# A change to a kernel

A Trainium2 kernel in Tile. Each change is traced through the code before it is run; then its result is given, and at the end why.

## The inputs

From the reference program:

~~~python
D_MODEL = 1024
BATCH = 1
SEQ = 1024
DEPTH = 1
N_MEM = 256
D_MIX = D_MODEL
ML_HEADS = 4
ML_DH = D_MIX // 2 // ML_HEADS
ML_W = ML_HEADS * ML_DH
ML_CHUNK = 64
CONV_W = 4
FX_HEADS = 8
FX_DH = (D_MIX - ML_W) // FX_HEADS
FX_W = FX_HEADS * FX_DH
Q_BLOCK = 128
X_HEADS = 4
X_DH = D_MODEL // X_HEADS
D_FF = 4 * D_MODEL
EPS = 1e-6
IN_SIZES = (2 * ML_W, ML_W, ML_W, ML_HEADS, ML_HEADS, FX_W, FX_W, FX_W, FX_HEADS)
IN_COLS = 4 * ML_W + 2 * ML_HEADS + 3 * FX_W + FX_HEADS
kernel_name = "hymba_mlstm_fox_hybrid"
_drawn_inputs = setup_inputs
def setup_inputs(seed: int = 0) -> dict:
    key = jax.random.key(seed)
    ks = jax.random.split(key, 24)
    f32 = jnp.float32
    def w(k, shape, fan_in):
        return jax.random.normal(k, shape, f32) * (fan_in ** -0.5)
    def gain(k, shape):
        return 1.0 + 0.1 * jax.random.normal(k, shape, f32)
    def small(k, shape):
        return 0.01 * jax.random.normal(k, shape, f32)
    return {
        "x": jax.random.normal(ks[0], (BATCH, SEQ, D_MODEL), f32),
        "mem": jax.random.normal(ks[1], (BATCH, N_MEM, D_MODEL), f32),
        "ln1": gain(ks[2], (DEPTH, D_MODEL)),
        "w_in": w(ks[3], (DEPTH, D_MODEL, IN_COLS), D_MODEL),
        "ml_conv_w": w(ks[4], (DEPTH, CONV_W, 2 * ML_W), CONV_W),
        "ml_conv_b": small(ks[5], (DEPTH, 2 * ML_W)),
        "ml_b_i": small(ks[6], (DEPTH, ML_HEADS)),
        "ml_b_f": 3.0 + 0.1 * jax.random.normal(ks[7], (DEPTH, ML_HEADS), f32),
        "ml_norm": gain(ks[8], (DEPTH, ML_W)),
        "fx_b_f": 3.0 + 0.1 * jax.random.normal(ks[9], (DEPTH, FX_HEADS), f32),
        "w_out": w(ks[10], (DEPTH, D_MIX, D_MODEL), D_MIX),
        "ln_x": gain(ks[11], (DEPTH, D_MODEL)),
        "ln_mem": gain(ks[12], (DEPTH, D_MODEL)),
        "w_xq": w(ks[13], (DEPTH, D_MODEL, D_MODEL), D_MODEL),
        "w_xkv": w(ks[14], (DEPTH, D_MODEL, 2 * D_MODEL), D_MODEL),
        "w_xo": w(ks[15], (DEPTH, D_MODEL, D_MODEL), D_MODEL),
        "ln2": gain(ks[16], (DEPTH, D_MODEL)),
        "w_ff1": w(ks[17], (DEPTH, D_MODEL, D_FF), D_MODEL),
        "w_ff2": w(ks[18], (DEPTH, D_FF, D_MODEL), D_FF),
        "ln_f": gain(ks[19], (D_MODEL,)),
    }
def setup_inputs(seed=0):
    import zlib
    import numpy as np
    out = dict(_drawn_inputs(seed))
    spreads = {}
    factors = {'ml_conv_b': 8.0,
     'ml_b_i': 64.0,
     'ml_b_f': 30.192,
     'fx_b_f': 31.696,
     'ln_x': 5.23,
     'ln_mem': 3.704}
    for name, (base, spread) in spreads.items():
        noise = np.random.default_rng([zlib.crc32(name.encode()), seed]).standard_normal(out[name].shape)
        drawn = base * np.exp(spread * noise) if base else spread * noise
        out[name] = __import__('jax').numpy.asarray(drawn.astype(out[name].dtype))
    for name, factor in factors.items():
        out[name] = (out[name] * factor).astype(out[name].dtype)
    return out
~~~

## The kernel

This version passes the check below. Lines that stand in the diff are not repeated here, as marked.

~~~python
from contextlib import ExitStack
import numpy as np
import concourse.bass as bass
import concourse.tile as tile
from concourse import mybir
from concourse._compat import with_exitstack
F32 = mybir.dt.float32
F32R = mybir.dt.float32r
AF = mybir.ActivationFunctionType
ALU = mybir.AluOpType
PSUM = bass.MemoryType.PSUM
DRAM = bass.MemoryType.DRAM
P = 128
T = 1024
TH = 512
D = 1024
KT = D // P
NM = 256
MLH = 4
FXH = 8
FXD = 64
XH = 4
DFF = 4096
EPS = 1e-6
BIG = 1e30
def log1p_poly(degree=11):
    n = 400
    t = np.cos(np.pi * (np.arange(n) + 0.5) / n)
    x = (t + 1) / 2
    c = np.polynomial.chebyshev.Chebyshev.fit(x, np.log1p(x) / x, degree - 1, domain=[0, 1])
    return [float(v) for v in c.convert(kind=np.polynomial.Polynomial).coef[::-1]]
@with_exitstack
def hybrid_layer(ctx: ExitStack, tc: tile.TileContext, a: dict, out: bass.AP):
    nc = tc.nc
    v, s, g = nc.vector, nc.scalar, nc.gpsimd
    pool = ctx.enter_context(tc.tile_pool(name="sb", bufs=1))
    psum = ctx.enter_context(tc.tile_pool(name="ps", bufs=1, space=PSUM))
    dram = ctx.enter_context(tc.tile_pool(name="dr", bufs=1, space=DRAM))
    count = [0]
    def name(tag):
        count[0] += 1
        return f"{tag}_{count[0]}"
    def sb(tag, shape, bufs, dt=F32):
# ... lines 44 to 61 stand in the diff
    ones = const("ones", [P, P])
# ... lines 63 to 70 stand in the diff
            s.activation(hi, src, AF.Copy)
            v.tensor_tensor(out=lo, in0=src, in1=hi.bitcast(F32), op=ALU.subtract)
        else:
# ... lines 74 to 83 stand in the diff
        nc.tensor.matmul(ps, w[1], x[0], start=first, stop=False)
        nc.tensor.matmul(ps, w[0], x[1], start=False, stop=False)
        nc.tensor.matmul(ps, w[0], x[0], start=False, stop=last)
# ... lines 87 to 99 stand in the diff
        v.tensor_tensor(out=out_, in0=y, in1=t, op=ALU.mult)
    def spread(ps, cols, n):
        for t in range(n):
            nc.tensor.matmul(ps[:, t * P : (t + 1) * P], cols[:, t : t + 1].broadcast_to([P, P]), ident, start=True, stop=True)
    def sum_cols(ps, src, n):
# ... lines 105 to 120 stand in the diff
        return rb
# ... lines 122 to 128 stand in the diff
        wv = both(w, lambda t: t.rearrange("p (k c) -> p k c", k=kn))
        for half, n in order or [(hf, n) for n in range(tiles) for hf in range(2)]:
            ps = mm()
            for k in range(kn):
                mm3(ps, both(wv, lambda t: t[:, k, n * P : (n + 1) * P]), both(x[half], lambda t: t[:, k]), k == 0, k == kn - 1)
            yield n, half, ps
    VEC = {}
    at = 0
# ... lines 137 to 156 stand in the diff
        split(wg[:, :, dst : dst + n_], wg[:, :, dst + 32 : dst + 32 + n_], wg_raw[:, :, src])
    lf = w4((GW, T))
    ii = w4((GW, T))
    for hf in range(2):
        ps = mm()
        for k in range(KT):
            for p_ in (1, 0):
# ... lines 164 to 170 stand in the diff
    s.activation(e, lf, AF.Abs)
    s.activation(e, e, AF.Exp, scale=-1.0)
    poly = log1p_poly()
    q = w4((GW, T))
    v.tensor_scalar(out=q, in0=e, scalar1=poly[0], scalar2=poly[1], op0=ALU.mult, op1=ALU.add)
    v.tensor_tensor(out=q, in0=q, in1=e, op=ALU.mult)
    for c in poly[2:]:
        v.scalar_tensor_tensor(out=q, in0=q, scalar=c, in1=e, op0=ALU.add, op1=ALU.mult)
    v.scalar_tensor_tensor(out=lf, in0=lf, scalar=0.0, in1=q, op0=ALU.min, op1=ALU.subtract)
    on = w4((GW, T))
    g.memset(on, 1.0)
    cum = e
    v.tensor_tensor_scan(out=cum, data0=on, data1=lf, initial=0.0, op0=ALU.mult, op1=ALU.add)
    rel = q
    v.tensor_tensor(out=rel, in0=ii, in1=cum, op=ALU.subtract)
    run = ii
    v.tensor_tensor_scan(out=run[0:MLH], data0=rel[0:MLH], data1=rel[0:MLH], initial=0.0, op0=ALU.max, op1=ALU.max)
    top = lf
    v.tensor_tensor(out=top[0:MLH], in0=cum[0:MLH], in1=run[0:MLH], op=ALU.add)
    neg = on
    v.tensor_scalar(out=neg[0:MLH], in0=run[0:MLH], scalar1=-1.0, scalar2=None, op0=ALU.mult)
    rows = dram.tile([16, T], F32, name="rows")
# ... lines 193 to 224 stand in the diff
            v.scalar_tensor_tensor(out=y, in0=z[:, j : j + T], scalar=vec[:, cw + j : cw + j + 1], in1=y, op0=ALU.mult, op1=ALU.add)
        t = z[:, 0:T]
        s.activation(t, y, AF.Tanh, scale=0.5)
        v.scalar_tensor_tensor(out=y, in0=t, scalar=1.0, in1=y, op0=ALU.add, op1=ALU.mult)
# ... lines 229 to 246 stand in the diff
                c0 = min(d0 * P, 256)
# ... lines 248 to 267 stand in the diff
            sum_cols(ps[:, 4:8], sq, 4)
            s.activation(dens[:, 4 * hf : 4 * hf + 4], ps[:, 0:4], AF.Abs)
# ... lines 270 to 276 stand in the diff
        rsqrt_cols(fac, sqs, 1.0 / P, 8)
        v.tensor_tensor(out=fac, in0=fac, in1=rd, op=ALU.mult)
        for hf in range(2):
            fb = sc()
            spread(fb, fac[:, 4 * hf : 4 * hf + 4], 4)
# ... lines 282 to 288 stand in the diff
    fqk = dram.tile([2, 2, 4, P, T], F32, name="fqk")
# ... lines 290 to 336 stand in the diff
                pw = wid // npc
                mx = []
                for b in range(npc):
                    sp = sc()
                    cols = slice(b * pw, b * pw + max(pw, 256))
# ... lines 342 to 444 stand in the diff
        norm_split(x1[hf], VEC["ln_x"], hi, lo)
        h2.append((hi, lo))
    kx, vx = [], []
    for i in range(4):
        t = w4((P, 4, NM), F32R)
        load(t.bitcast(F32), kxd[i])
        kx.append(t)
    for i in range(4):
# ... lines 453 to 502 stand in the diff
        norm_split(x2[hf], VEC["ln2"], hi, lo)
# ... lines 504 to 527 stand in the diff
        ff_down(b, us)
# ... lines 529 to 535 stand in the diff
    f = lambda n: np.asarray(i[n])
    fm = lambda x: np.ascontiguousarray(x.T.reshape(8, 128, -1).transpose(1, 0, 2))
    vc = lambda x: x.reshape(-1, 128).T
    w_in = f("w_in")[0]
    o = np.cumsum([0, 1024, 512, 512, 4, 4, 512, 512, 512, 8])
# ... lines 541 to 546 stand in the diff
        + [f("ml_conv_w")[0].reshape(4, 8, 128).transpose(2, 1, 0).reshape(128, 32)]
        + [vc(f("ml_conv_b")[0]), vc(f("ml_norm")[0]), pad(f("ml_b_i")[0]), pad(np.concatenate([f("ml_b_f")[0], f("fx_b_f")[0]]))],
        axis=1,
    )
    xkv = f("w_xkv")[0]
    return {
        "x": fm(f("x")[0]),
        "mem": fm(f("mem")[0]),
# ... lines 555 to 563 stand in the diff
        "w_xo": stat(f("w_xo")[0]),
        "w_ff1": stat(f("w_ff1")[0]),
        "w_ff2": np.stack([stat(f("w_ff2")[0][512 * b : 512 * b + 512], 256) for b in range(8)]),
    }
def kernel(**inputs):
    import concourse.bacc as _bacc
    from concourse.bass_utils import run_bass_kernel_spmd as _run
    arrays = _layout(inputs)
# ... lines 572 to 578 stand in the diff
    return np.ascontiguousarray(y.transpose(2, 1, 0)).reshape(1, T, D)
~~~

## The check

Each version is built for the chip and then run in the instruction-level simulator with its race detector on. The run must end, and the outputs must be finite and agree with the reference within bounds. A version can fail by a data race, a semaphore race, a deadlock, NaN or inf, wrong values, a read of memory that it has not written, or a refusal by the build. The simulator fills memory that was never written with NaN and refuses most reads of bytes that still belong to an earlier tile. Tile gives a tile its slot at its first write; tiles of one tag take their slots in the order in which the code first writes them, while other ready work may be reordered; a deadlock over slots is found when the kernel is built. The race detector takes semaphore waits and drains, with what follows from them, as order. Queue order serves between TensorE's matmuls and transposes, except in the row-tile case below; on another engine it does not order a compute instruction's write after an earlier compute instruction's read, whatever the distance. It also counts as data races, when nothing orders them, two engines on one PSUM bank and 32-partition quadrant, reads included; two matmuls from different row tiles of one tiling mode into one bank and quadrant; and two Pool instructions in which different Q7 cores both read or both write the same 16 partitions, the cores being counted from each operand's start partition. A wait on an engine's compute instruction covers its earlier compute instructions. Most reads of SBUF or PSUM bytes last written under another tensor's name are refused, padding included.

## Change 1, to the kernel above

~~~diff
--- before.py
+++ after.py
@@ -44,18 +44,24 @@
         return pool.tile(shape, dt, tag=tag, name=name(tag), bufs=bufs)
     def act(dt=F32R):
         return sb("act", [P, 8, TH], 6, dt)
+    BUFS = dict(a=2, b=2, c=2, d=2, e=2, f=2, g=1, p=2)
     def w4(shape=(P, 1024), dt=F32):
-        return sb("w4", list(shape), 9, dt)
-    def w2(shape=(P, 512), dt=F32):
-        return sb("w2", list(shape), 8, dt)
-    def col(n=1):
-        return sb("col", [P, 8], 16)[:, :n]
+        t = sb("w4", [P, 1024], 9, dt)[: shape[0]]
+        return t.rearrange("p (a b) -> p a b", b=shape[2]) if len(shape) == 3 else t
+    def z4():
+        return sb("z4", [P, T + 3], 2)
+    def w2(tag, n=512, dt=F32, p=P):
+        return sb("r_" + tag, [P, 512], BUFS[tag], dt)[:p, :n]
+    def col(tag, n=1, bufs=3):
+        return sb("c_" + tag, [P, 8], bufs)[:, :n]
     def sc():
-        return psum.tile([P, 512], F32, tag="sc", name=name("sc"), bufs=4)
+        return psum.tile([P, 512], F32, tag="sc", name=name("sc"), bufs=3)
     def tp():
         return psum.tile([P, 512], F32, tag="tp", name=name("tp"), bufs=2)
     def mm():
         return psum.tile([P, 512], F32, tag="mm", name=name("mm"), bufs=2)
+    def ov_():
+        return psum.tile([P, 512], F32, tag="ov", name=name("ov"), bufs=1)
     def const(n, shape, dt=F32):
         return pool.tile(shape, dt, tag=n, name=n, bufs=1)
     load = nc.sync.dma_start
@@ -63,8 +69,8 @@
     g.memset(ones, 1.0)
     ident = const("ident", [P, P])
     g.affine_select(out=ident, in_=ones, pattern=[[-1, P]], compare_op=ALU.is_equal, fill=0.0, base=0, channel_multiplier=1)
-    eps = const("eps", [P, 1])
-    g.memset(eps, EPS)
+    half = const("half", [P, 8])
+    g.memset(half, -0.5)
     vec = const("vec", [P, a["vec"].shape[1]])
     def split(hi, lo, src, scale=None):
         if scale is None:
@@ -74,10 +80,10 @@
             s.activation(hi, src, AF.Copy, scale=scale)
             v.scalar_tensor_tensor(out=lo, in0=src, scalar=scale, in1=hi.bitcast(F32), op0=ALU.mult, op1=ALU.subtract)
     def weights(src):
-        raw = sb("wr", [P, 1024], 3)
+        raw = sb("wr", [P, 1024], 2)
         load(raw, src)
-        hi = sb("wh", [P, 1024], 4, F32R)
-        lo = sb("wl", [P, 1024], 4, F32R)
+        hi = sb("wh", [P, 1024], 3, F32R)
+        lo = sb("wl", [P, 1024], 3, F32R)
         split(hi, lo, raw)
         return hi, lo
     def mm3(ps, w, x, first, last):
@@ -87,13 +93,11 @@
     def both(pair, f):
         return f(pair[0]), f(pair[1])
     def rsqrt_cols(out_, sums, scale, n):
-        var = col(n)
+        var = col("var", n)
         v.tensor_scalar(out=var, in0=sums, scalar1=scale, scalar2=EPS, op0=ALU.mult, op1=ALU.add)
-        root = col(n)
-        s.activation(root, var, AF.Sqrt)
-        y = col(n)
-        v.reciprocal(y, root)
-        t = col(n)
+        y = col("y", n)
+        g.tensor_tensor(out=y, in0=var, in1=half[:, :n], op=ALU.pow)
+        t = col("t", n)
         v.tensor_tensor(out=t, in0=y, in1=y, op=ALU.mult)
         v.tensor_tensor(out=t, in0=t, in1=var, op=ALU.mult)
         v.tensor_scalar(out=t, in0=t, scalar1=-0.5, scalar2=1.5, op0=ALU.mult, op1=ALU.add)
@@ -105,16 +109,16 @@
         for t in range(n):
             nc.tensor.matmul(ps[:, t : t + 1], src[:, t * P : (t + 1) * P], ones[:, 0:1], start=True, stop=True)
     def norm_spread(x, n=TH):
-        acc = w2((P, n))
+        acc = w2("b", n)
         for k in range(KT):
-            sq = acc if k == 0 else w2((P, n))
+            sq = acc if k == 0 else w2("c", n)
             s.activation(sq, x[:, k], AF.Square)
             if k:
                 v.tensor_tensor(out=acc, in0=sq, in1=acc, op=ALU.add)
         nt = n // P
         ps = tp()
         sum_cols(ps, acc, nt)
-        r = col(nt)
+        r = col("r", nt)
         rsqrt_cols(r, ps[:, :nt], 1.0 / D, nt)
         rb = tp()
         spread(rb, r, nt)
@@ -122,7 +126,7 @@
     def norm_split(x, gain, hi, lo, n=TH):
         rb = norm_spread(x, n)
         for k in range(KT):
-            h = w2((P, n))
+            h = w2("f", n)
             v.scalar_tensor_tensor(out=h, in0=x[:, k], scalar=vec[:, gain + k : gain + k + 1], in1=rb[:, :n], op0=ALU.mult, op1=ALU.mult)
             split(hi[:, k], lo[:, k], h)
     def proj(w, x, tiles, kn=KT, order=None):
@@ -137,20 +141,55 @@
     for n_, w_ in (("ln1", 8), ("ln_x", 8), ("ln_mem", 8), ("ln2", 8), ("ln_f", 8), ("conv_w", 32), ("conv_b", 8), ("ml_norm", 4), ("b_i", 1), ("b_f", 1)):
         VEC[n_] = at
         at += w_
+    load(vec, a["vec"])
+    kxd = dram.tile([4, P, 4, NM], F32, name="kxd")
+    vxd = dram.tile([4, P, 1024], F32, name="vxd")
+    def mem_norm():
+        xm = act(F32).rearrange("p a b -> p (a b)")[:, : KT * NM].rearrange("p (k c) -> p k c", k=KT)
+        load(xm, a["mem"])
+        hm = act().rearrange("p a b -> p (a b)").rearrange("p (e k c) -> p e k c", e=2, k=KT)
+        norm_split(xm, VEC["ln_mem"], hm[:, 0], hm[:, 1], NM)
+        return hm
+    def mem_keys(hm, n):
+        w = both(weights(a["w_xk"][n]), lambda t: t.rearrange("p (k c) -> p k c", k=KT))
+        ps = mm()
+        for k in range(KT):
+            mm3(ps[:, :NM], both(w, lambda t: t[:, k]), (hm[:, 0, k], hm[:, 1, k]), k == 0, k == KT - 1)
+        hi, lo = w2("p", NM, F32R), w2("p", NM, F32R)
+        split(hi, lo, ps[:, :NM])
+        load(kxd[n // 4, :, n % 4], hi.bitcast(F32))
+        load(kxd[2 + n // 4, :, n % 4], lo.bitcast(F32))
+    def mem_values(hm, c):
+        pss = [mm(), mm()]
+        for i in range(4):
+            w = both(weights(a["w_xv"][c, i]), lambda t: t.rearrange("p (k c) -> p k c", k=2))
+            for t in range(2):
+                for k in range(2 * i, 2 * i + 2):
+                    x = (hm[:, 0, k, t * P : (t + 1) * P], hm[:, 1, k, t * P : (t + 1) * P])
+                    mm3(pss[t], x, both(w, lambda z: z[:, k % 2]), k == 0, k == KT - 1)
+        for t in range(2):
+            ps = pss[t]
+            hi, lo = w2("p", dt=F32R), w2("p", dt=F32R)
+            split(hi, lo, ps)
+            load(vxd[t, :, c * 512 : (c + 1) * 512], hi.bitcast(F32))
+            load(vxd[2 + t, :, c * 512 : (c + 1) * 512], lo.bitcast(F32))
+    hm = mem_norm()
     xs = [act(F32), act(F32)]
     h = [(act(), act()), (act(), act())]
     for k in range(KT):
         load(xs[0][:, k], a["x"][:, k, 0:TH])
-        if k == 0:
-            load(vec, a["vec"])
     for k in range(0, KT, 4):
         load(xs[1][:, k : k + 4], a["x"][:, k : k + 4, TH:])
     for hf in range(2):
         norm_split(xs[hf], VEC["ln1"], *h[hf])
+    for n in range(8):
+        mem_keys(hm, n)
+    for n in range(2):
+        mem_values(hm, n)
     GW = 12
     wg_raw = const("wg_raw", [P, KT, 16])
     load(wg_raw, a["w_gate"])
-    wg = const("wg", [P, KT, P], F32R)
+    wg = w4((P, KT, P), F32R)
     g.memset(wg.bitcast(F32), 0.0)
     for src, dst in ((slice(0, 4), 0), (slice(4, 16), 64)):
         n_ = src.stop - src.start
@@ -164,7 +203,7 @@
                 nc.tensor.matmul(ps, wg[:, k], h[hf][p_][:, k], start=k == 0 and p_ == 1, stop=k == KT - 1 and p_ == 0)
         sl = slice(hf * TH, hf * TH + TH)
         for dst, q, b in ((ii, 0, "b_i"), (lf, 64, "b_f")):
-            t = w2((GW, TH))
+            t = w2("g", TH, p=GW)
             s.activation(t, ps[q + 32 : q + 32 + GW], AF.Copy)
             v.scalar_tensor_tensor(out=dst[:, sl], in0=ps[q : q + GW], scalar=vec[0:GW, VEC[b] : VEC[b] + 1], in1=t, op0=ALU.add, op1=ALU.add)
     e = w4((GW, T))
@@ -193,32 +232,34 @@
     load(rows[0:12, :], rel)
     load(rows[12:16, :], neg[0:MLH])
     gcol = const("gcol", [P, 8, GW])
+    ncol = const("ncol", [P, 8, FXH])
     emc = const("emc", [P, 8, MLH])
     tps = tp()
     for j in range(8):
         nc.tensor.transpose(tps[:, j * GW : (j + 1) * GW], rel[:, j * P : (j + 1) * P], ident[:GW, :GW])
     v.tensor_copy(gcol.rearrange("p a b -> p (a b)"), tps[:, : 8 * GW])
+    v.tensor_scalar(out=ncol, in0=gcol[:, :, MLH:], scalar1=-1.0, scalar2=None, op0=ALU.mult)
     tps = tp()
     for j in range(8):
         nc.tensor.transpose(tps[:, j * MLH : (j + 1) * MLH], top[0:MLH, j * P : (j + 1) * P], ident[:MLH, :MLH])
     s.activation(emc.rearrange("p a b -> p (a b)"), tps[:, : 8 * MLH], AF.Exp, scale=-1.0)
     def token_major(w_src, sink):
-        ws = [weights(w_src[c]) for c in range(4)]
-        ws = [both(w, lambda t: t.rearrange("p (k c) -> p k c", k=2)) for w in ws]
-        for t in range(8):
-            hf, tt = divmod(t, 4)
-            ps = mm()
-            for k in range(KT):
-                x = both(h[hf], lambda z: z[:, k, tt * P : (tt + 1) * P])
-                mm3(ps, x, both(ws[k // 2], lambda z: z[:, k % 2]), k == 0, k == KT - 1)
-            sink(t, ps)
+        for c in range(2):
+            ws = [both(weights(w_src[c, i]), lambda t: t.rearrange("p (k c) -> p k c", k=4)) for i in range(2)]
+            for t in range(8):
+                hf, tt = divmod(t, 4)
+                ps = mm()[:, 0:256]
+                for k in range(KT):
+                    x = both(h[hf], lambda z: z[:, k, tt * P : (tt + 1) * P])
+                    mm3(ps, x, both(ws[k // 4], lambda z: z[:, k % 4]), k == 0, k == KT - 1)
+                sink(t, c, ps)
     def conv_silu(n, hi, lo):
         w = weights(a["w_in"][n])
-        z = sb("z", [P, T + 3], 2)
+        z = z4()
         g.memset(z[:, 0:3], 0.0)
         for _, hf, ps in proj(w, h, 1):
             s.activation(z[:, 3 + hf * TH : 3 + hf * TH + TH], ps, AF.Copy)
-        y = w4()
+        y = z4()[:, :T]
         cw = VEC["conv_w"] + 4 * n
         v.tensor_scalar(out=y, in0=z[:, 0:T], scalar1=vec[:, cw : cw + 1], scalar2=vec[:, VEC["conv_b"] + n : VEC["conv_b"] + n + 1], op0=ALU.mult, op1=ALU.add)
         for j in range(1, 4):
@@ -229,18 +270,18 @@
         split(hi, lo, y, 0.5)
     mix = dram.tile([2, 2, P, KT, TH], F32, name="mix")
     mv = (act(), act())
-    def mv_sink(t, ps):
-        split(mv[0][:, t], mv[1][:, t], ps)
+    def mv_sink(t, c, ps):
+        split(mv[0][:, t, c * 256 : c * 256 + 256], mv[1][:, t, c * 256 : c * 256 + 256], ps)
     def ml_head(hd, q, k, og):
-        fac = col(8)
+        fac = col("fac", 8)
         nums = []
-        dens = col(8)
-        sqs = col(8)
+        dens = col("dens", 8)
+        sqs = col("sqs", 8)
         for hf in range(2):
-            nmb = w2()
+            nmb = w2("a")
             load(nmb, rows[12 + hd : 13 + hd, hf * TH : hf * TH + TH].broadcast_to([P, TH]))
-            num = tp()
-            acc = w2()
+            num = ov_()
+            acc = w2("b")
             last = 4 * hf + 3
             for j in range(last + 1):
                 d0 = max(0, j - 4 * hf)
@@ -248,20 +289,20 @@
                 sp = sc()
                 ks = both(k, lambda z: z[:, j * P : (j + 1) * P])
                 mm3(sp[:, c0:], ks, both(q, lambda z: z[:, hf * TH + c0 : hf * TH + TH]), True, True)
-                wt = acc if j == 0 else w2()
+                wt = acc if j == 0 else w2("c")
                 s.activation(wt[:, c0:], nmb[:, c0:], AF.Exp, bias=gcol[:, j, hd : hd + 1])
                 if j >= 4 * hf:
                     n_ = d0 * P + P - c0
                     g.affine_select(out=wt[:, c0 : c0 + n_], in_=wt[:, c0 : c0 + n_], pattern=[[1, n_]], compare_op=ALU.is_ge, fill=0.0, base=c0 - d0 * P, channel_multiplier=-1)
                 v.scalar_tensor_tensor(out=wt[:, c0:], in0=sp[:, c0:], scalar=float(P) ** -0.5, in1=wt[:, c0:], op0=ALU.mult, op1=ALU.mult)
-                wh, wl = w2(dt=F32R), w2(dt=F32R)
+                wh, wl = w2("d", dt=F32R), w2("e", dt=F32R)
                 split(wh[:, c0:], wl[:, c0:], wt[:, c0:])
                 if j:
                     g.tensor_tensor(out=acc[:, c0:], in0=wt[:, c0:], in1=acc[:, c0:], op=ALU.add)
                 mm3(num[:, c0:], both(mv, lambda z: z[:, j, hd * P : (hd + 1) * P]), (wh[:, c0:], wl[:, c0:]), j == 0, j == last)
-            nsb = w4()[:, :TH]
+            nsb = w2("f")
             s.activation(nsb, num, AF.Copy)
-            sq = w2()
+            sq = w2("g")
             s.activation(sq, num, AF.Square)
             ps = sc()
             sum_cols(ps[:, 0:4], acc, 4)
@@ -270,7 +311,7 @@
             v.tensor_copy(sqs[:, 4 * hf : 4 * hf + 4], ps[:, 4:8])
             nums.append(nsb)
         v.tensor_tensor(out=dens, in0=dens, in1=emc[:, :, hd], op=ALU.max)
-        rd = col(8)
+        rd = col("rd", 8)
         v.reciprocal(rd, dens)
         v.tensor_tensor(out=sqs, in0=sqs, in1=rd, op=ALU.mult)
         v.tensor_tensor(out=sqs, in0=sqs, in1=rd, op=ALU.mult)
@@ -282,7 +323,7 @@
             y = nums[hf]
             v.scalar_tensor_tensor(out=y, in0=y, scalar=vec[:, VEC["ml_norm"] + hd : VEC["ml_norm"] + hd + 1], in1=fb, op0=ALU.mult, op1=ALU.mult)
             v.scalar_tensor_tensor(out=y, in0=og[:, hf * TH : hf * TH + TH], scalar=1.0, in1=y, op0=ALU.add, op1=ALU.mult)
-            yh, yl = w2(dt=F32R), w2(dt=F32R)
+            yh, yl = w2("p", dt=F32R), w2("p", dt=F32R)
             split(yh, yl, y, 0.5)
             load(mix[hf, 0, :, hd], yh.bitcast(F32))
             load(mix[hf, 1, :, hd], yl.bitcast(F32))
@@ -290,47 +331,56 @@
     def fx_project(which, n):
         w = weights(a["w_in"][12 + 4 * which + n])
         for _, hf, ps in proj(w, h, 1):
-            hi, lo = w2(dt=F32R), w2(dt=F32R)
+            hi, lo = w2("p", dt=F32R), w2("p", dt=F32R)
             split(hi, lo, ps, FXD ** -0.5 if which == 0 else None)
             load(fqk[which, 0, n, :, hf * TH : hf * TH + TH], hi.bitcast(F32))
             load(fqk[which, 1, n, :, hf * TH : hf * TH + TH], lo.bitcast(F32))
-    for hd in range(MLH):
+    fvd = dram.tile([8, P, 2, 512], F32, name="fvd")
+    def fv_sink(t, c, ps):
+        o = w2("p", dt=F32R).rearrange("p (h c) -> p h c", h=4)
+        split(o[:, :, 0:FXD], o[:, :, FXD:], ps.rearrange("p (h c) -> p h c", h=4))
+        load(fvd[t, :, c], o.rearrange("p h c -> p (h c)").bitcast(F32))
+    def ml_project(hd):
         q = (w4(dt=F32R), w4(dt=F32R))
         k = (w4(dt=F32R), w4(dt=F32R))
         conv_silu(hd, *q)
         conv_silu(MLH + hd, *k)
-        if hd == 0:
-            token_major(a["w_mv"], mv_sink)
         og = w4()
         for _, hf, ps in proj(weights(a["w_in"][8 + hd]), h, 1):
             s.activation(og[:, hf * TH : hf * TH + TH], ps, AF.Tanh, scale=0.5)
-        ml_head(hd, q, k, og)
+        return q, k, og
+    token_major(a["w_mv"], mv_sink)
+    ready = ml_project(0)
+    for hd in range(MLH):
+        ml_head(hd, *ready)
+        if hd < MLH - 1:
+            ready = ml_project(hd + 1)
+        else:
+            token_major(a["w_fv"], fv_sink)
         fx_project(0, hd)
         fx_project(1, hd)
-    fv = [act(), act()]
-    def fv_sink(t, ps):
-        o = fv[t // 4].rearrange("p a b -> p (a b)").rearrange("p (j h c) -> p j h c", j=4, h=FXH)[:, t % 4]
-        pv = ps.rearrange("p (h c) -> p h c", h=FXH)
-        split(o[:, :, 0:FXD], o[:, :, FXD:], pv)
-    token_major(a["w_fv"], fv_sink)
-    fvv = [t.rearrange("p a b -> p (a b)").rearrange("p (j h c) -> p j h c", j=4, h=FXH) for t in fv]
+    fv = []
+    for t in range(8):
+        o = w4(dt=F32R)
+        load(o.bitcast(F32), fvd[t].rearrange("p a b -> p (a b)"))
+        fv.append(o.rearrange("p (h c) -> p h c", h=FXH))
     def fx_head(hd, om):
         n, e = divmod(hd, 2)
         rng = slice(e * FXD, e * FXD + FXD)
-        qs, kh, kl = w4(dt=F32R), w4(dt=F32R), w4(dt=F32R)
+        hs = act().rearrange("p a b -> p (a b)").rearrange("p (i c) -> p i c", i=4)
+        qs, kh, kl = hs[:, 0], hs[:, 1], hs[:, 2]
         for t, which, parts in ((qs, 0, (0, 1)), (kh, 1, (0, 0)), (kl, 1, (1, 1))):
             for r, part in enumerate(parts):
                 load(t[r * FXD : (r + 1) * FXD].bitcast(F32), fqk[which, part, n, rng, :])
-        ncb = w4()
+        ncb = hs[:, 3].bitcast(F32)
         load(ncb, rows[4 + hd : 5 + hd, :].broadcast_to([P, T]))
         for hf in range(2):
             pt = act(F32).rearrange("p a b -> p (a b)").rearrange("p (i c) -> p i c", i=4)
             for d in range(4):
                 i = 4 * hf + d
                 wid = (i + 1) * P
-                z = w4()
-                cc = col()
-                v.tensor_scalar(out=cc, in0=gcol[:, i, 4 + hd : 5 + hd], scalar1=-1.0, scalar2=None, op0=ALU.mult)
+                z = z4()[:, :T]
+                cc = ncol[:, i, hd : hd + 1]
                 g.tensor_scalar(out=z[:, :wid], in0=ncb[:, :wid], scalar1=1.0, scalar2=cc, op0=ALU.mult, op1=ALU.add)
                 g.affine_select(out=z[:, wid - P : wid], in_=z[:, wid - P : wid], pattern=[[-1, P]], compare_op=ALU.is_ge, fill=-BIG, base=0, channel_multiplier=1)
                 npc = 1 if wid <= 512 else 2
@@ -342,103 +392,81 @@
                     qt = qs[:, i * P : (i + 1) * P]
                     nc.tensor.matmul(sp[:, : max(pw, 256)], qt, kl[:, cols], start=True, stop=False)
                     nc.tensor.matmul(sp[:, : max(pw, 256)], qt, kh[:, cols], start=False, stop=True)
-                    m = col()
+                    m = col("mx", bufs=8)
                     v.tensor_tensor_reduce(out=pt[:, d, b * pw : (b + 1) * pw], in0=sp[:, :pw], in1=z[:, b * pw : (b + 1) * pw], scale=-1.0, scalar=3e38, op0=ALU.add, op1=ALU.min, accum_out=m)
                     mx.append(m)
                 m = mx[0]
                 if npc == 2:
                     v.tensor_tensor(out=m, in0=mx[0], in1=mx[1], op=ALU.min)
-                den = col()
+                den = col("den", bufs=4)
                 s.activation(pt[:, d, :wid], pt[:, d, :wid], AF.Exp, bias=m, scale=-1.0, accum_out=den)
-                rden = col()
+                rden = col("rden", bufs=4)
                 v.reciprocal(rden, den)
                 g.tensor_scalar(out=pt[:, d, :wid], in0=pt[:, d, :wid], scalar1=rden, scalar2=1.0, op0=ALU.mult, op1=ALU.mult)
             last = 4 * hf + 3
-            ov = mm()
+            ov = ov_()
             for j in range(last + 1):
                 d0 = max(0, j - 4 * hf)
                 c0 = min(d0 * P, 256)
                 ps = tp()
                 for d in range(d0, 4):
                     nc.tensor.transpose(ps[:, d * P : (d + 1) * P], pt[:, d, j * P : (j + 1) * P], ident)
-                ph, pl = w2(dt=F32R), w2(dt=F32R)
+                ph, pl = w2("d", dt=F32R), w2("e", dt=F32R)
                 if d0 == 3:
                     g.memset(ph[:, 256:384].bitcast(F32), 0.0)
                     g.memset(pl[:, 256:384].bitcast(F32), 0.0)
                 split(ph[:, d0 * P :], pl[:, d0 * P :], ps[:, d0 * P :])
-                vt = fvv[j // 4][:, j % 4, hd]
+                vt = fv[j][:, hd]
                 nc.tensor.matmul(ov[:, c0:], vt, pl[:, c0:], start=j == 0, stop=False)
                 nc.tensor.matmul(ov[:, c0:], vt, ph[:, c0:], start=False, stop=j == last)
-            t = w2()
+            t = w2("g")
             s.activation(t[0:FXD], ov[FXD:], AF.Copy)
-            v.tensor_tensor(out=om[rng, hf * TH : hf * TH + TH], in0=ov[0:FXD], in1=t[0:FXD], op=ALU.add)
-    kxd = dram.tile([4, P, 4, NM], F32, name="kxd")
-    vxd = dram.tile([4, P, 1024], F32, name="vxd")
-    def mem_norm():
-        xm = act(F32).rearrange("p a b -> p (a b)")[:, : KT * NM].rearrange("p (k c) -> p k c", k=KT)
-        load(xm, a["mem"])
-        hm = act().rearrange("p a b -> p (a b)").rearrange("p (e k c) -> p e k c", e=2, k=KT)
-        norm_split(xm, VEC["ln_mem"], hm[:, 0], hm[:, 1], NM)
-        return hm
-    def mem_keys(hm, n):
-        w = both(weights(a["w_xk"][n]), lambda t: t.rearrange("p (k c) -> p k c", k=KT))
-        ps = mm()
-        for k in range(KT):
-            mm3(ps[:, :NM], both(w, lambda t: t[:, k]), (hm[:, 0, k], hm[:, 1, k]), k == 0, k == KT - 1)
-        hi, lo = w2((P, NM), F32R), w2((P, NM), F32R)
-        split(hi, lo, ps[:, :NM])
-        load(kxd[n // 4, :, n % 4], hi.bitcast(F32))
-        load(kxd[2 + n // 4, :, n % 4], lo.bitcast(F32))
-    def mem_values(hm, c):
-        ws = [both(weights(a["w_xv"][c, i]), lambda t: t.rearrange("p (k c) -> p k c", k=2)) for i in range(4)]
-        for t in range(2):
-            ps = mm()
-            for k in range(KT):
-                x = (hm[:, 0, k, t * P : (t + 1) * P], hm[:, 1, k, t * P : (t + 1) * P])
-                mm3(ps, x, both(ws[k // 2], lambda z: z[:, k % 2]), k == 0, k == KT - 1)
-            hi, lo = w2(dt=F32R), w2(dt=F32R)
-            split(hi, lo, ps)
-            load(vxd[t, :, c * 512 : (c + 1) * 512], hi.bitcast(F32))
-            load(vxd[2 + t, :, c * 512 : (c + 1) * 512], lo.bitcast(F32))
+            v.tensor_tensor(out=om[hf][rng], in0=ov[0:FXD], in1=t[0:FXD], op=ALU.add)
+    x1d = dram.tile([2, P, KT, TH], F32, name="x1d")
+    def mix_load(k0):
+        out_ = []
+        for hf in range(2):
+            t = act().rearrange("p (e k) c -> p e k c", e=2)
+            for p_ in range(2):
+                load(t[:, p_].bitcast(F32), mix[hf, p_, :, k0 : k0 + 4])
+            out_.append((t[:, 0], t[:, 1]))
+        return out_
+    def out_proj(part, src, hf, sink):
+        for c in range(4):
+            w = both(weights(a["w_out"][part, c]), lambda t: t.rearrange("p (k c) -> p k c", k=4))
+            for e in range(2):
+                for hf_ in hf:
+                    ps = mm()
+                    for k in range(4):
+                        mm3(ps, both(w, lambda t: t[:, k, e * P : (e + 1) * P]), both(src[hf_], lambda t: t[:, k]), k == 0, k == 3)
+                    sink(2 * c + e, hf_, ps)
+    def half_sink(n, hf, ps):
+        t = w2("p")
+        load(t, a["x"][:, n, hf * TH : hf * TH + TH])
+        v.tensor_tensor(out=t, in0=ps, in1=t, op=ALU.add)
+        load(x1d[hf, :, n], t)
     for hd in range(FXH):
         if hd % 2 == 0:
-            om = w4()
+            om = [w2("f"), w2("f")]
         fx_head(hd, om)
-        if hd == 0:
-            hm = mem_norm()
         if hd % 2:
             for hf in range(2):
-                hi, lo = w2(dt=F32R), w2(dt=F32R)
-                split(hi, lo, om[:, hf * TH : hf * TH + TH])
+                hi, lo = w2("p", dt=F32R), w2("p", dt=F32R)
+                split(hi, lo, om[hf])
                 load(mix[hf, 0, :, MLH + hd // 2], hi.bitcast(F32))
                 load(mix[hf, 1, :, MLH + hd // 2], lo.bitcast(F32))
-        if hd < 6:
-            for n in range(8):
-                if n * 6 // 8 == hd:
-                    mem_keys(hm, n)
-        else:
-            mem_values(hm, hd - 6)
-    x1d = dram.tile([2, P, KT, TH], F32, name="x1d")
-    def residual_proj(w_src, src, base, keep):
-        outs = []
-        for hf in range(2):
-            y = act(F32)
-            for n in range(KT):
-                for _, _, ps in proj(weights(w_src[n]), src, 1, order=[(hf, 0)]):
-                    t = w2()
-                    load(t, base(hf, n))
-                    v.tensor_tensor(out=y[:, n], in0=ps, in1=t, op=ALU.add)
-                    if keep is not None:
-                        load(keep[hf, :, n], y[:, n])
-            outs.append(y)
-        return outs
-    mx_ = []
-    for hf in range(2):
-        hi, lo = act(), act()
-        for p_, t in enumerate((hi, lo)):
-            load(t.bitcast(F32), mix[hf, p_])
-        mx_.append((hi, lo))
-    x1 = residual_proj(a["w_out"], mx_, lambda hf, n: a["x"][:, n, hf * TH : hf * TH + TH], x1d)
+    out_proj(0, mix_load(0), (0, 1), half_sink)
+    mix_fx = mix_load(MLH)
+    x1 = []
+    for hf in range(2):
+        y = act(F32)
+        def full_sink(n, hf, ps):
+            t = w2("p")
+            load(t, x1d[hf, :, n])
+            v.tensor_tensor(out=y[:, n], in0=ps, in1=t, op=ALU.add)
+            load(x1d[hf, :, n], y[:, n])
+        out_proj(1, mix_fx, (hf,), full_sink)
+        x1.append(y)
     h2 = []
     for hf in range(2):
         hi, lo = act(), act()
@@ -453,50 +481,59 @@
         t = w4(dt=F32R)
         load(t.bitcast(F32), vxd[i])
         vx.append(t)
-    def cross_q(hf):
-        hi, lo = act(), act()
-        for n in range(KT):
-            for _, _, ps in proj(weights(a["w_xq"][n]), h2, 1, order=[(hf, 0)]):
-                split(hi[:, n], lo[:, n], ps, 1.0 / 16.0)
-        return hi, lo
-    def cross_attend(q, hf):
+    def cross_head(hd, hf, oh, ol):
+        q = []
+        for kk in range(2):
+            t = w4(dt=F32R).rearrange("p (e c) -> p e c", e=2)
+            for _, _, ps in proj(weights(a["w_xq"][2 * hd + kk]), h2, 1, order=[(hf, 0)]):
+                split(t[:, 0], t[:, 1], ps, 1.0 / 16.0)
+            q.append((t[:, 0], t[:, 1]))
+        pts = [(w2("d", dt=F32R), w2("e", dt=F32R)) for _ in range(2)]
+        for ip in range(2):
+            pr = w2("a")
+            den, rden, mxc = col("den", 2, 4), col("rden", 2, 4), col("mx", 2, 8)
+            sp = sc()
+            for ii_ in range(2):
+                tok = slice((2 * ip + ii_) * P, (2 * ip + ii_ + 1) * P)
+                for kk in range(2):
+                    n = 2 * hd + kk
+                    mm3(sp[:, ii_ * NM : (ii_ + 1) * NM], both(q[kk], lambda z: z[:, tok]), (kx[n // 4][:, n % 4], kx[2 + n // 4][:, n % 4]), kk == 0, kk == 1)
+            v.tensor_reduce(out=mxc, in_=sp.rearrange("p (h c) -> p h c", h=2), axis=mybir.AxisListType.X, op=ALU.max, negate=True)
+            for ii_ in range(2):
+                c = slice(ii_ * NM, (ii_ + 1) * NM)
+                s.activation(pr[:, c], sp[:, c], AF.Exp, bias=mxc[:, ii_ : ii_ + 1], accum_out=den[:, ii_ : ii_ + 1])
+            v.reciprocal(rden, den)
+            for ii_ in range(2):
+                c = slice(ii_ * NM, (ii_ + 1) * NM)
+                g.tensor_scalar(out=pr[:, c], in0=pr[:, c], scalar1=rden[:, ii_ : ii_ + 1], scalar2=1.0, op0=ALU.mult, op1=ALU.mult)
+            ps = tp()
+            for m in range(2):
+                for ii_ in range(2):
+                    nc.tensor.transpose(ps[:, (2 * m + ii_) * P : (2 * m + ii_ + 1) * P], pr[:, ii_ * NM + m * P : ii_ * NM + (m + 1) * P], ident)
+            for m in range(2):
+                th, tl = pts[m]
+                split(th[:, ip * 256 : ip * 256 + 256], tl[:, ip * 256 : ip * 256 + 256], ps[:, m * 256 : m * 256 + 256])
+        for kk in range(2):
+            n = 2 * hd + kk
+            ov = ov_()
+            for m in range(2):
+                mm3(ov, (vx[m][:, n * P : (n + 1) * P], vx[2 + m][:, n * P : (n + 1) * P]), pts[m], m == 0, m == 1)
+            split(oh[:, n], ol[:, n], ov)
+    os_ = []
+    for hf in range(2):
         oh, ol = act(), act()
         for hd in range(XH):
-            pts = [(w2(dt=F32R), w2(dt=F32R)) for _ in range(2)]
-            for ip in range(2):
-                pr = w2()
-                den, rden, mxc = col(2), col(2), col(2)
-                sp = sc()
-                for ii_ in range(2):
-                    tok = slice((2 * ip + ii_) * P, (2 * ip + ii_ + 1) * P)
-                    for kk in range(2):
-                        n = 2 * hd + kk
-                        mm3(sp[:, ii_ * NM : (ii_ + 1) * NM], both(q, lambda z: z[:, n, tok]), (kx[n // 4][:, n % 4], kx[2 + n // 4][:, n % 4]), kk == 0, kk == 1)
-                v.tensor_reduce(out=mxc, in_=sp.rearrange("p (h c) -> p h c", h=2), axis=mybir.AxisListType.X, op=ALU.max, negate=True)
-                for ii_ in range(2):
-                    c = slice(ii_ * NM, (ii_ + 1) * NM)
-                    s.activation(pr[:, c], sp[:, c], AF.Exp, bias=mxc[:, ii_ : ii_ + 1], accum_out=den[:, ii_ : ii_ + 1])
-                v.reciprocal(rden, den)
-                for ii_ in range(2):
-                    c = slice(ii_ * NM, (ii_ + 1) * NM)
-                    v.tensor_scalar(out=pr[:, c], in0=pr[:, c], scalar1=rden[:, ii_ : ii_ + 1], scalar2=None, op0=ALU.mult)
-                ps = tp()
-                for m in range(2):
-                    for ii_ in range(2):
-                        nc.tensor.transpose(ps[:, (2 * m + ii_) * P : (2 * m + ii_ + 1) * P], pr[:, ii_ * NM + m * P : ii_ * NM + (m + 1) * P], ident)
-                for m in range(2):
-                    th, tl = pts[m]
-                    split(th[:, ip * 256 : ip * 256 + 256], tl[:, ip * 256 : ip * 256 + 256], ps[:, m * 256 : m * 256 + 256])
-            for kk in range(2):
-                n = 2 * hd + kk
-                ov = mm()
-                for m in range(2):
-                    mm3(ov, (vx[m][:, n * P : (n + 1) * P], vx[2 + m][:, n * P : (n + 1) * P]), pts[m], m == 0, m == 1)
-                split(oh[:, n], ol[:, n], ov)
-        return oh, ol
-    qs_ = [cross_q(0), cross_q(1)]
-    os_ = [cross_attend(qs_[0], 0), cross_attend(qs_[1], 1)]
-    x2 = residual_proj(a["w_xo"], os_, lambda hf, n: x1d[hf, :, n], None)
+            cross_head(hd, hf, oh, ol)
+        os_.append((oh, ol))
+    x2 = []
+    for hf in range(2):
+        y = act(F32)
+        for n in range(KT):
+            for _, _, ps in proj(weights(a["w_xo"][n]), os_, 1, order=[(hf, 0)]):
+                t = w2("p")
+                load(t, x1d[hf, :, n])
+                v.tensor_tensor(out=y[:, n], in0=ps, in1=t, op=ALU.add)
+        x2.append(y)
     h3 = []
     for hf in range(2):
         hi, lo = act(), act()
@@ -504,24 +541,31 @@
         h3.append((hi, lo))
     NB = 8
     def ff_up(b):
-        us = []
-        for n in range(4):
-            uh, ul = w4(dt=F32R), w4(dt=F32R)
-            for _, hf, ps in proj(weights(a["w_ff1"][4 * b + n]), h3, 1):
+        us = [(w4(dt=F32R), w4(dt=F32R)) for _ in range(4)]
+        ws = {}
+        order = [(n, hf) for n in range(4) for hf in range(2)]
+        if b == 0:
+            order = [(n, hf) for hf in range(2) for n in range(3)] + order[6:]
+        for n, hf in order:
+            if n not in ws:
+                ws[n] = weights(a["w_ff1"][4 * b + n])
+            for _, _, ps in proj(ws[n], h3, 1, order=[(hf, 0)]):
                 sl = slice(hf * TH, hf * TH + TH)
-                r = w2()
+                r = w2("a")
                 s.activation(r, ps, AF.Relu)
                 v.tensor_tensor(out=r, in0=r, in1=r, op=ALU.mult)
-                split(uh[:, sl], ul[:, sl], r)
-            us.append((uh, ul))
+                split(us[n][0][:, sl], us[n][1][:, sl], r)
         return us
     def ff_down(b, us):
-        ws = [both(weights(a["w_ff2"][b, c]), lambda t: t.rearrange("p (k c) -> p k c", k=4)) for c in range(4)]
         order = [(n, hf) for n in range(KT) for hf in range(2)] if b < NB - 1 else [(n, hf) for hf in range(2) for n in range(KT)]
+        at = None
         for n, hf in order:
+            if at != n // 2:
+                at = n // 2
+                w = both(weights(a["w_ff2"][b, at]), lambda t: t.rearrange("p (k c) -> p k c", k=4))
             ps = mm()
             for k in range(4):
-                mm3(ps, both(ws[n // 2], lambda t: t[:, k, (n % 2) * P : (n % 2 + 1) * P]), both(us[k], lambda t: t[:, hf * TH : hf * TH + TH]), k == 0, k == 3)
+                mm3(ps, both(w, lambda t: t[:, k, (n % 2) * P : (n % 2 + 1) * P]), both(us[k], lambda t: t[:, hf * TH : hf * TH + TH]), k == 0, k == 3)
             v.tensor_tensor(out=x2[hf][:, n], in0=ps, in1=x2[hf][:, n], op=ALU.add)
     for b in range(NB):
         us = ff_up(b)
@@ -529,7 +573,7 @@
     for hf in range(2):
         rb = norm_spread(x2[hf])
         for k in range(KT):
-            y = w2()
+            y = w2("f")
             v.scalar_tensor_tensor(out=y, in0=x2[hf][:, k], scalar=vec[:, VEC["ln_f"] + k : VEC["ln_f"] + k + 1], in1=rb, op0=ALU.mult, op1=ALU.mult)
             load(out[:, k, hf * TH : hf * TH + TH], y)
 def _layout(i):
@@ -541,6 +585,7 @@
     part = lambda n: w_in[:, o[n] : o[n + 1]]
     stat = lambda w, c=128: np.ascontiguousarray(w.reshape(w.shape[0] // 128, 128, w.shape[1] // c, c).transpose(2, 1, 0, 3)).reshape(w.shape[1] // c, 128, -1)
     mov = lambda w: np.ascontiguousarray(w.reshape(4, 2, 128, 512).transpose(0, 2, 1, 3)).reshape(4, 128, 1024)
+    mov4 = lambda w: np.ascontiguousarray(w.reshape(2, 4, 128, 2, 256).transpose(3, 0, 2, 1, 4)).reshape(2, 2, 128, 1024)
     pad = lambda x: np.pad(x, (0, 128 - x.size))[:, None]
     vec = np.concatenate(
         [vc(f(n).reshape(-1)) for n in ("ln1", "ln_x", "ln_mem", "ln2", "ln_f")]
@@ -555,9 +600,9 @@
         "vec": np.ascontiguousarray(vec),
         "w_gate": np.ascontiguousarray(np.concatenate([part(3), part(4), part(8)], axis=1).reshape(8, 128, 16).transpose(1, 0, 2)),
         "w_in": np.concatenate([stat(part(n)) for n in (0, 2, 5, 6)]),
-        "w_mv": mov(part(1)),
-        "w_fv": mov(part(7)),
-        "w_out": stat(f("w_out")[0]),
+        "w_mv": mov4(part(1)),
+        "w_fv": mov4(part(7)),
+        "w_out": np.stack([stat(f("w_out")[0][512 * e : 512 * e + 512], 256) for e in range(2)]),
         "w_xq": stat(f("w_xq")[0]),
         "w_xk": stat(np.ascontiguousarray(xkv[:, :1024])),
         "w_xv": np.stack([mov(np.ascontiguousarray(xkv[:, 1024 + 512 * c : 1536 + 512 * c])) for c in range(2)]),
@@ -572,7 +617,7 @@
     nc = _bacc.Bacc("TRN2", target_bir_lowering=False, num_devices=1)
     aps = {n: nc.dram_tensor(n, x.shape, mybir.dt.from_np(x.dtype), kind="ExternalInput").ap() for n, x in arrays.items()}
     out = nc.dram_tensor("out", [P, KT, T], F32, kind="ExternalOutput").ap()
-    with tile.TileContext(nc) as tc:
+    with tile.TileContext(nc, schedule_with_timeline_sim=True) as tc:
         hybrid_layer(tc, aps, out)
     r = _run(nc, [arrays], core_ids=[0])
     y = r.results[0]["out"]
~~~

### Trace

1. The diff, in order.
 - Helpers: `w4` stays at 9 slots of 4 KiB but becomes a view; new `z4` (2), `w2` by tag through `BUFS`, `col` by tag; PSUM `sc` 4→3, new `ov` (1).
 - `eps` becomes `half`; `weights` goes to 2/3/3 slots; `rsqrt_cols` uses a Pool `pow`.
 - `norm_spread` and `norm_split` use tags b, c, f. The memory norm, keys and values move to the front. `wg` moves into `w4`; the gate `t` takes tag g.
 - `ncol` is new. `token_major` works in 256-column halves, `conv_silu` uses `z4`, `mv_sink` takes `c`, and `ml_head` takes tags a to g and `ov`.
 - `fvd` in DRAM is reloaded as eight `w4` tiles. `fx_head` packs its operands into one `act` tile; `om` becomes two f tiles.
 - `mix_load`, `out_proj`, `half_sink` and `full_sink` replace `residual_proj`.
 - `cross_head` puts its queries in `w4`. The `ff_up` order, the weight loading in `ff_down` and the host layouts change.

2. PSUM: 3 + 2 + 2 + 1 = 8 tiles of 2 KiB. The Trainium skill's PSUM page gives 8 banks of 2 KiB per partition, so it is exactly full and fits.

3. SBUF bytes per partition.
 - `act` 6×16384 = 98304, `w4` 9×4096 = 36864, `z4` 2×4128 = 8256.
 - `r_` tags: seven double-buffered and one single, 15×2048 = 30720. `wr`/`wh`/`wl` 8×4096 = 32768. Running sum: 206912.
 - Constants: 512+512+32+352+512+384+256+128 = 2688. Columns: eight tags of 3, plus 8+4+4, so 40×32 = 1280.
 - Total 210880. The skill's SBUF page leaves about 208 KiB = 212992. It fits with about 2 KiB over.

4. Do `act` slots run out at the front? First writes go xm, hm, xs0, xs1, h0 hi, h0 lo: six. h1 hi takes xm's slot after the memory norm, and h1 lo takes xs0's after its norm. Neither release depends on h1. `mv` then takes the slots of hm and xs1, both finished earlier in the code. Closed.

5. Early `w4`: `wg`, `lf`, `ii`, `e`, `q`, `on` are six. `ml_project(0)` adds five, 11 in all, but `wg` is released after the gate matmuls and the rest after their loads and transposes, none of which needs a later tile. Later `ml_project(hd + 1)` follows `ml_head(hd)`, so the previous five can be released. The eight `fv` tiles then fit in nine slots, since `fx_head` takes no `w4`. Closed.

6. Layouts. `mov4` maps (i,k,p,c,col) to (c,i,p,k,col); `token_major` indexes `w_src[c, i]` and `z[:, k % 4]`, so k = 5 reads i = 1, row 1. `fv_sink` writes four heads of 128 columns at `fvd[t, :, c]`; the reload places head 5 at c = 1, h = 1, matching `fv[j][:, hd]`. `w_out` is split by 512 input rows, matching `part` and `k0`. These agree.

7. `mem_values` holds two `mm` tiles: `pss[0]` starts, then `pss[1]`, and each weight chunk serves both before release. Different banks, two slots. Closed. `om[hf][rng]` is filled by head pairs: rows 0:64 then 64:128, before `split(hi, lo, om[hf])`. Both f slots are free of `nums` by then. Closed.

8. Late `act`: two mix, two mix_fx and two x1 are six; h2 reuses the four mix slots. oh and ol for hf 0 take x1's; for hf 1 they take those of h2[0], last read at hf 0. x2 takes h2[1]'s. h3 takes the os_ slots. Closed.

9. Does `w4` suffice in the cross attention? `kx` writes four `w4` tiles through `t = w4((P, 4, NM), F32R)`, and `vx` writes four through `t = w4(dt=F32R)`. Those are eight live tiles. They cannot be released early: `kx[n // 4]` and `kx[2 + n // 4]` are read with n up to 7 for both halves, so kx[1] and kx[3] are first used at hd = 2, and every `vx[m]`, `vx[2 + m]` is read through the last `cross_head`. One slot remains.

10. First trip, hd = 0, hf = 0. kk = 0: `t = w4(dt=F32R).rearrange(...)` is first written by `split(t[:, 0], t[:, 1], ps, 1.0 / 16.0)` and takes slot nine. kk = 1 asks for another `w4`: a tenth live tile. Which release could feed it? The q[0] tile is last read at ip = 1, ii_ = 1, kk = 0, in the `mm3` of `both(q[kk], lambda z: z[:, tok])`.

11. Could that last read run before q[1] is written? For ip = 0, ii_ = 0 the code runs kk = 0 and then kk = 1 into `sp`; kk = 1 reads q[1]. The ii_ = 1, kk = 0 matmul writes the same `sp` tile and bank after it, and two TensorE instructions on one bank keep queue order, so it stays behind. The q[0] release waits for a matmul behind one that reads q[1], while q[1] waits for the q[0] slot. Releasing `kx` or `vx` needs the attention to finish, which needs q[1] too. The cycle has no exit.

12. Does the previous code show why nine was enough? There the queries were `hi, lo = act(), act()`, so only kx and vx used `w4`, eight of nine. The change moved queries into `w4` without raising 9.

13. Remaining places. FFN: `us` is eight `w4` tiles, within nine. In `ff_up` at b = 0, three weight sets are live at once, matching 3 slots of `wh`/`wl`; the fourth waits for n = 0, whose use ends earlier. `pts` takes two d and two e tiles, both slots, released after `ov`. The Pool `pow` reads two SBUF operands with `half[:, :n]`, written by `g.memset(half, -0.5)`; the Trainium skill does not say whether `pow` is barred there.

14. The slot cycle is independent of the schedule and would be met while the kernel is built, ahead of any run. The other places closed, save the small doubt about `pow`. The forecast is a deadlock over `w4` at the second query tile of the first cross head.

Verdict before the run: it deadlocks (chance of passing: 4 in 100).

### Result

The version deadlocked.

~~~text
DeadlockException: Deadlock detected!
Tile r_p_1864_8745 (needed by I-8746, InstDMACopy from kernel.py::534) is waiting for a slot of tag 'r_p' of pool 'sb' (bufs=2); all of that tag's slots are held by r_p_1854_8677, r_p_1859_8711.
Tile w4_1628_7445 (needed by I-7477, InstActivation from kernel.py::80) is waiting for a slot of tag 'w4' of pool 'sb' (bufs=9); all of that tag's slots are held by w4_1613_7393, w4_1614_7395, w4_1615_7397, w4_1616_7399, w4_1617_7401, w4_1618_7403, w4_1619_7405, w4_1620_7407, w4_1623_7411.
Tile mm_1660_7606 (needed by I-7607, InstMatmult from kernel.py::90) is waiting for a slot of tag 'mm' of pool 'ps' (bufs=2); all of that tag's slots are held by mm_1632_7452, mm_1655_7572.
Tile wh_1709_7876 (needed by I-7878, InstActivation from kernel.py::77) is waiting for a slot of tag 'wh' of pool 'sb' (bufs=3); all of that tag's slots are held by wh_1658_7602, wh_1681_7722, wh_1686_7756.
Tile wr_1738_8030 (needed by I-8031, InstDMACopy from kernel.py::84) is waiting for a slot of tag 'wr' of pool 'sb' (bufs=2); all of that tag's slots are held by wr_1708_7874, wr_1713_7908.
If the tiles on a line above must be live at the same time, raise bufs= for their tag or give some of them another tag.
  line 620, in kernel: with tile.TileContext(nc, schedule_with_timeline_sim=True) as tc:
~~~

## Trying a fix

Steps 9 to 11 found it: `w4_1628_7445` is likely the second query tile, while all nine `w4` slots hold `kx`, `vx` and the first query. A repair must give both queries slots; `z4`'s two, idle after `fx_head`, add no bytes, whereas `bufs=10` would exceed about 208 KiB.

~~~diff
--- before.py
+++ after.py
@@ -49,6 +49,6 @@
         t = sb("w4", [P, 1024], 9, dt)[: shape[0]]
         return t.rearrange("p (a b) -> p a b", b=shape[2]) if len(shape) == 3 else t
-    def z4():
-        return sb("z4", [P, T + 3], 2)
+    def z4(dt=F32):
+        return sb("z4", [P, T + 3], 2, dt)
     def w2(tag, n=512, dt=F32, p=P):
         return sb("r_" + tag, [P, 512], BUFS[tag], dt)[:p, :n]
@@ -485,5 +485,5 @@
         q = []
         for kk in range(2):
-            t = w4(dt=F32R).rearrange("p (e c) -> p e c", e=2)
+            t = z4(F32R)[:, :T].rearrange("p (e c) -> p e c", e=2)
             for _, _, ps in proj(weights(a["w_xq"][2 * hd + kk]), h2, 1, order=[(hf, 0)]):
                 split(t[:, 0], t[:, 1], ps, 1.0 / 16.0)
~~~

Both queries of a head fit in the two `z4` slots, and their score matmuls precede the next head's queries in the code, so each release is reachable. `kx` and `vx` keep eight `w4` slots. SBUF stays at 210880 bytes and the three trailing columns are never read. What remains is a fault that the build had not reached, such as the Pool `pow`, or a race seen only in the run; neither looks likely. Chance of passing: 84 in 100.

The patched version passed the check.

The run confirms that both queries fit in `z4`'s two slots and that the Pool `pow` passes; the patched version was not run on a chip. The patch cures the fault: the queries no longer ask for a `w4` slot. The next head's queries wait for this head's score matmuls. The idle `r_c` and `r_f` slots could hold the halves too. "never read" holds for the queries but not for every `z4` tile: `conv_silu` reads the trailing columns through `z[:, j : j + T]`.

## Why change 1 failed

A tag needs as many slots as its tiles that must be live together, and a slot returns only after its tile's last reader. Tile applies this while it orders the instructions. Before the change the queries lived in `act` tiles, so the cross attention asked tag `w4` for the `kx` and `vx` tiles alone and one slot stayed spare.

On a chip. The build stops while the instructions are being ordered, so no program exists and nothing reaches a chip.

The trace in hindsight. The forecast was right, and steps 9 to 11 decided it. Recounted: SBUF 206912 + 2688 + 1280 = 210880 against about 208 KiB, PSUM 3 + 2 + 2 + 1 = 8, and eight of nine `w4` slots in the old cross attention. The patched version keeps the Pool `pow` with `half[:, :n]`, so the doubt left open in step 13 is settled for this check. It also keeps every tag's slot count, so the places closed in steps 2 to 8 caused no failure there.

To carry over. When a change moves operands into a tag that already holds long-lived tiles, count the tiles live at the first consumer against that tag's slots. Then check whether an earlier tile's last reader stands behind a reader of the tile still waiting.
